# A change to a kernel

A Trainium2 kernel in raw Bass. Each change is traced through the code before it is run; then its result is given, and at the end why.

## The inputs

From the reference program:

~~~python
D_MODEL = 1024
BATCH = 1
SEQ = 512
DEPTH = 1
N_META = 16
CHUNK = 64
PAD_FRONT = (-N_META) % CHUNK
CONV_W = 4
RMS_EPS = 1e-6
L2_EPS = 1e-6
LB_FLOOR = 1e-30
A_HEADS = 4
A_DK = 128
A_DV = 128
B_HEADS = 4
B_DK = 128
B_DV = 128
C_HEADS = 4
C_DK = 64
C_DV = 128
C_GK_RANK = 16
C_GK_NORM = 16.0
BRANCH_W = 512
N_BRANCH = 3
N_GROUPS = 4
EXP_PER_GROUP = 8
EXPERT_HIDDEN = 256
TOP_K = 2
IN_SPLITS = (
    A_HEADS * A_DK,
    A_HEADS * A_DK,
    A_HEADS * A_DV,
    A_HEADS * A_DV,
    B_HEADS * (2 * B_DK + B_DV),
    B_HEADS,
    B_HEADS,
    B_HEADS * B_DV,
    C_HEADS * C_DK,
    C_HEADS * C_DK,
    C_HEADS * C_DV,
    C_GK_RANK,
    C_HEADS * C_DV,
    N_BRANCH * D_MODEL,
)
IN_COLS = sum(IN_SPLITS)
kernel_name = "hybrid_hgrn2_gdn_gla_hmoe"
~~~

The reference program's inputs, by name, type and shape:

~~~text
x: float32 [1, 512, 1024]
meta_tokens: float32 [16, 1024]
norm_mix: float32 [1, 1024]
w_in: float32 [1, 1024, 8728]
hgrn_lb_logits: float32 [1, 512]
hgrn_norm: float32 [1, 128]
gdn_conv: float32 [1, 4, 1536]
gdn_a_log: float32 [1, 4]
gdn_dt_bias: float32 [1, 4]
gdn_norm: float32 [1, 128]
gla_gk_w2: float32 [1, 16, 256]
gla_gk_b: float32 [1, 256]
gla_norm: float32 [1, 128]
w_branch: float32 [1, 3, 512, 1024]
w_out: float32 [1, 1024, 1024]
norm_ffn: float32 [1, 1024]
router_group_w: float32 [1, 1024, 4]
router_group_b: float32 [1, 4]
router_expert_w: float32 [1, 1024, 32]
router_expert_b: float32 [1, 32]
expert_w_gate: float32 [1, 4, 8, 1024, 256]
expert_w_up: float32 [1, 4, 8, 1024, 256]
expert_w_down: float32 [1, 4, 8, 256, 1024]
norm_final: float32 [1024]
~~~

## The kernel

This version passes the check below. Parts that the changes do not touch are left out, as marked.

~~~python
import numpy as np
import concourse.bass as bass
from concourse import mybir
from contextlib import ExitStack
F32 = mybir.dt.float32
I32 = mybir.dt.int32
ALU = mybir.AluOpType
ACT = mybir.ActivationFunctionType
AX = mybir.AxisListType
P = 128
D = 1024
KD = D // P
SEQ, META = 512, 16
TOK = META + SEQ
NT = SEQ // P
LEVELS = 7
PADTOK = P + SEQ
NTP = NT + 1
NB, BW = 3, 512
NG, NE, HID = 4, 8, 256
# ... lines 21 to 35 stand in the diff
K_DESC = K_E64 + NX + EXTRA
K_J = K_DESC + NE
K_I64 = K_J + 16
K_NUM = K_I64 + SLOTS
K_HALF = K_NUM + 2 * NT
KCOLS = K_HALF + 1
def constants():
# ... lines 43 to 47 left out
    for l in range(LEVELS):
        up = ((s ^ t) >> l == 1) & (s < t)
        c[:, K_UP + l * P:K_UP + (l + 1) * P] = up
        c[:, K_LOW + l * P:K_LOW + (l + 1) * P] = up.T
    n = np.arange(TOK)
    c[:, K_RESET:K_RESET + TOK] = ~((n == 0) | ((n >= META) & ((n - META) % P == 0)))
    c[:, K_E64:K_E64 + NX + EXTRA] = np.arange(NX + EXTRA) * SLOTS
# ... lines 55 to 63 stand in the diff
        self.sem, self.names, self.at, self.base = sem, names, 0, base
        self.index = {n: k + 1 for k, n in enumerate(names)}
        assert len(self.index) == len(names)
    def after(self, name, i=0):
        return self.sem, i * len(self.names) + (self.base + self.index[name])
    def rounds(self, i):
        return self.sem, i * len(self.names) + self.base
    def begin(self, engine):
        engine.nop().then_inc(self.sem, self.base)
    def did(self, name):
        assert self.names[self.at % len(self.names)] == name, (name, self.names[self.at % len(self.names)])
        self.at += 1
        return self.sem, 1
def hybrid_trunk(nc, x, meta_tokens, norm_mix, w_in, hgrn_lb_logits, hgrn_norm, gdn_conv, gdn_a_log,
# ... lines 78 to 81 left out
    with ctx:
        def sb(name, shape, dt=F32):
            return ctx.enter_context(nc.sbuf_tensor(name, shape, dt))
        sems = {}
        def sem(name):
            if name not in sems:
                sems[name] = ctx.enter_context(nc.semaphore(name))
            return sems[name]
        C = sb("C", [P, KCOLS])
        ident, inc, strict = C[:, K_ID:K_ID + P], C[:, K_INC:K_INC + P], C[:, K_STR:K_STR + P]
# ... lines 92 to 96 left out
        ones = sb("ones", [P, P])
# ... lines 98 to 103 left out
        one_c, eps_c, q_eps = col[:, 0:1], col[:, 1:2], col[:, 2:3]
        rowsT = sb("rowsT", [P, NROWS])
        gates = sb("gates", [P, NB * KD, SEQ])
        yT = sb("yT", [P, NB * BW // P, SEQ])
        ARENA = 29500
# ... lines 109 to 111 left out
        RING = 10
# ... lines 113 to 122 left out
        ps = ctx.enter_context(nc.psum_tensor("ps", [P, 8 * 512], F32))
        def bank(n, w=512):
            return ps[:, n * 512:n * 512 + w]
# ... lines 126 to 132 left out
        def over(ap, n):
            return ap.unsqueeze(1).broadcast_to([ap.shape[0], n, ap.shape[1]])
        def tiles(ap, n=NT):
            return ap.rearrange("p (n t) -> p n t", n=n)
        u2_dram = nc.dram_tensor("normed_tokens", [SEQ, D], F32).ap()
# ... lines 138 to 155 left out
        pe0 = Steps(sem("setup_pe"), ["um", "u0", "rows"] + [f"u{i}" for i in range(1, NT)] + ["small", "cols", "gcol", "gbrow"])
        act0 = Steps(sem("setup_act"), ["lnm", "rsm", "ln0", "rs0", "sq1", "ln1", "rs1", "ln2", "rs2", "sq3", "ln3", "rs3",
                                        "gk", "lb1", "lb2", "am", "ab", "e", "l", "ea", "sgm", "eg", "egl", "ekd"])
        dve0 = Steps(sem("setup_dve"), ["ones", "c1", "c2", "c3", "sqm", "sq0", "dm", "d0", "sq2", "d1", "rows", "um", "u0", "d2", "d3",
# ... lines 160 to 162 left out
        def setup_sync(sp):
            sp.dma_start(xt[:, 0, :], xv[:, 0, :]).then_inc(sem("x_loaded0"), 16)
            sp.dma_start(C[:, 0:P], consts[:, 0:P]).then_inc(sem("ident_loaded"), 16)
            for at, src in ((R_NORM, norm_mix[0].rearrange("(a b) -> a b", b=P)),
# ... lines 167 to 173 stand in the diff
            sp.dma_start(bcol[:, 0:4], gdn_a_log[0:1, :].broadcast_to([P, 4])).then_inc(sem("small_loaded"), 16)
            sp.dma_start(bcol[:, 4:8], gdn_dt_bias[0:1, :].broadcast_to([P, 4])).then_inc(sem("small_loaded"), 16)
# ... lines 176 to 180 left out
        def setup_vector(v):
            def square(name, src, r, out_):
                v.tensor_tensor_reduce(scr[0:r], src, src, 1.0, 0.0, ALU.mult, ALU.add, accum_out=out_).then_inc(*dve0.did(name))
# ... lines 184 to 186 left out
            def normed(name, lo, n, b, rows):
                v.wait_ge(*pe0.after(name))
                v.tensor_tensor(uT[:, :, lo:lo + n], ps[:, b * 512:b * 512 + KD * n].rearrange("p (k t) -> p k t", k=KD),
                                rowsT[:, R_NORM:R_NORM + KD].unsqueeze(2).broadcast_to([P, KD, n]), ALU.mult
                                ).then_inc(*dve0.did(name))
# ... lines 192 to 202 left out
            v.tensor_scalar(dmeta, ident[0:META, 0:META], ssq[0:META, 4:5], None, ALU.mult).then_inc(*dve0.did("dm"))
# ... lines 204 to 209 left out
            v.tensor_copy(rowsT[:, :], bank(6, NROWS)).then_inc(*dve0.did("rows"))
# ... lines 211 to 222 left out
            v.tensor_tensor(lbc[:, 4:8], lbc[:, 4:8], lbc[:, 8:12], ALU.mult).then_inc(*dve0.did("lb"))
# ... lines 224 to 240 left out
            v.scalar_tensor_tensor(q_dec, q_dec, 0.0, q_la, ALU.max, ALU.add).then_inc(*dve0.did("sp"))
# ... lines 242 to 303 left out
        def setup_tensor(t):
            t.wait_ge(sem("ident_loaded"), 16)
            t.wait_ge(*dve0.after("dm"))
# ... lines 307 to 309 left out
            for i in range(NT):
# ... lines 311 to 313 left out
                for k in range(KD):
                    mm = t.matmul(bank(2 * i + k // 4)[:, k % 4 * P:(k % 4 + 1) * P], xt[:, i, k * P:(k + 1) * P],
# ... lines 316 to 322 stand in the diff
            for k in range(KD):
                for lo in (0, HALF):
                    mm = t.matmul(wide(2)[0:24, lo:lo + HALF], small_w[:, k, :], uT[:, k, lo:lo + HALF],
                                  start=(k == 0), stop=(k == KD - 1))
            mm.then_inc(*pe0.did("small"))
# ... lines 328 to 335 left out
        A_R, B_R, C_R, CH = 4, 4, 2, 2
        CK = P // CH
# ... lines 338 to 372 left out
        AT = {"a": {"f": wide(0), "q": real(1), "g": real(0), "v": wide(1), "t0": real(0), "t1": real(1)},
# ... lines 374 to 383 left out
            def after(self, name):
                return self.sem, self.index[name]
            def did(self, name):
                assert self.names[self.at] == name, (name, self.names[self.at])
                self.at += 1
                return self.sem, 1
# ... lines 390 to 426 left out
        def both(names):
            return [f"{n}_{s}" for n in names for s in range(CH)]
        c_pe = Order("c_pe", [x for r in range(C_R) for x in
# ... lines 430 to 440 left out
        def c_finish_names():
            return [x for s in range(CH) for x in (f"y1_{s}", f"y_{s}")]
        c_dve = Order("c_dve", [x for r in range(C_R) for x in
                                each(r, ["k", "f", "ls", "lf", "b"]) + each(r - 1, c_finish_names() if r else []) +
# ... lines 445 to 452 stand in the diff
        a_fb, a_k, a_b, a_lf, a_tmp, a_eke = (w.take(TOK) for _ in range(6))
        a_q, a_eb, a_qe = (w.take(SEQ) for _ in range(3))
# ... lines 455 to 481 left out
        c_pm = [w.take(SEQ) for _ in range(CH)]
# ... lines 483 to 499 left out
        HP = P // 2
# ... lines 501 to 509 left out
        def gram_bank(n):
            return bank(4 + n % 2)
# ... lines 512 to 1086 left out
        def mixers_vector(v):
            def tt(q, name, out_, a_, b2, op=ALU.mult):
                v.tensor_tensor(out_, a_, b2, op).then_inc(*q.did(name))
            def pick(q, name, pm, l, src):
                v.tensor_copy(next_spare(), one_c)
                v.copy_predicated(tiles(pm), over(up(l).bitcast(I32), NT), tiles(src)).then_inc(*q.did(name))
# ... lines 1093 to 1245 left out
            for r in range(B_R):
# ... lines 1247 to 1309 left out
                for c in range(NTP):
# ... lines 1311 to 1313 left out
                    if c < NT:
                        v.wait_ge(*b_pe.after(f"S{c}.{r}"))
                        src = bank(7)[:, c % 2 * P:(c % 2 + 1) * P]
# ... lines 1317 to 1325 left out
            for r in range(C_R):
# ... lines 1327 to 1349 left out
                for l in LV:
                    if l + 1 < LEVELS:
                        diff(c_dve, c_act, c_dd, c_b, l + 1, r)
                    weigh(c_dve, c_act, c_zz, c_ee, c_k, c_q, l, r, c_pe.after(f"gr{l - 2}_{CH - 1}.{r}") if l >= 2 else None)
                    if l == 0:
# ... lines 1355 to 1360 stand in the diff
                    if l in (2, 3):
                        s = l - 2
                        v.wait_ge(*c_act.after(f"lg_{s}.{r}"))
                        v.scalar_tensor_tensor(c_sg[s], c_g[s], 0.0, c_sg[s], ALU.min, ALU.subtract).then_inc(*c_dve.did(f"tg_{s}.{r}"))
                    if l in (3, 4):
                        s = l - 3
                        v.wait_ge(*c_act.after(f"sg_{s}.{r}"))
# ... lines 1368 to 1378 stand in the diff
                    v.wait_ge(*c_pe.after(f"gr{LEVELS - 1}_{s}.{r}"))
                    v.wait_ge(*c_dve.after(f"P{LEVELS - 2}_{s}.{r}"))
                    pick(c_dve, f"P{LEVELS - 1}_{s}.{r}", c_pm[s], LEVELS - 1, gram_bank(s))
# ... lines 1382 to 1389 left out
        def tail():
            mixers_done = [c_dve.after(f"y_{CH - 1}.{C_R - 1}"), c_pe.after(f"ss_{CH - 1}.{C_R - 1}")]
            wo = arena[:, ARENA - KD * D:].rearrange("p (k c) -> p k c", k=KD)
            h = yT[:, 0:2 * NT, :].rearrange("p (i a) t -> p i (a t)", a=2)
            u2 = gates[:, 8:16, :].rearrange("p (i a) t -> p i (a t)", a=2)
            u2T = gates[:, 0:KD, :]
            wr = gates[:, 16, 0:288].rearrange("p (k c) -> p k c", k=KD)
            rb = gates[:, 16, 288:324]
# ... lines 1398 to 1413 stand in the diff
            def small(*shape):
                n = int(np.prod(shape))
                at[0] += n
                assert at[0] <= 900
                ap = rw[:, at[0] - n:at[0]]
                if len(shape) == 2:
                    return ap.rearrange("p (a b) -> p a b", a=shape[0])
                return ap
            ss2 = small(NT)
            lg = small(NT, NG + NX)
            c_w = [small(NT), small(NT)]
            def sync(sp):
# ... lines 1426 to 1431 left out
                sp.dma_start(h, x[0].rearrange("(i p) d -> p i d", p=P)).then_inc(sem("x_again"), 16)
                sp.dma_start(nf, norm_ffn[0:1, :].broadcast_to([P, D])).then_inc(sem("tail_small"), 16)
                sp.dma_start(nfin, norm_final.unsqueeze(0).broadcast_to([P, D])).then_inc(sem("tail_small"), 16)
                sp.dma_start(wr[:, :, 0:NG], router_group_w[0].rearrange("(k p) c -> p k c", p=P)).then_inc(sem("tail_small"), 16)
                sp.dma_start(wr[:, :, NG:], router_expert_w[0].rearrange("(k p) c -> p k c", p=P)).then_inc(sem("tail_small"), 16)
                sp.dma_start(rb[:, 0:NG], router_group_b[0:1, :].broadcast_to([P, NG])).then_inc(sem("tail_small"), 16)
                sp.dma_start(rb[:, NG:], router_expert_b[0:1, :].broadcast_to([P, NX])).then_inc(sem("tail_small"), 16)
            def scalar(a):
# ... lines 1440 to 1548 stand in the diff
                def tt(name, out_, a_, b_, op):
                    step(name, v.tensor_tensor(out_, a_, b_, op))
                def ts(name, out_, a_, s1, op0, s2=None, op1=None):
# ... lines 1552 to 1566 stand in the diff
                red("es", el, sel.rearrange("p i g e -> p i e g"), ALU.add)
                for n, o_, m_ in (("1", o1, m1), ("2", o2, m2)):
                    if n == "2":
                        step("n2", v.scalar_tensor_tensor(el, o1, -1e30, el, ALU.mult, ALU.add))
                    red("m" + n, m_, el, ALU.max)
                    tt("e" + n, t8, el, wide(m_, NE), ALU.is_ge)
                    tt("q" + n, t8, t8, over(DESC, NT), ALU.mult)
# ... lines 1574 to 1637 stand in the diff
            xT = [gates[:, 4 + 2 * n:6 + 2 * n, :].rearrange("p a t -> p (a t)").rearrange("p (k t) -> p k t", k=KD)
                  for n in range(2)]
            hid = [gates[:, 8, n * P:(n + 1) * P] for n in range(2)]
# ... lines 1641 to 1685 left out
            def esync(sp):
                for n in (1, 2):
                    load_weights(sp, n, n)
                def keep_rows(i):
                    sp.wait_ge(*dve2.after(f"u{i}"))
                    sp.dma_start(u2_dram[i * P:(i + 1) * P, :], u2[:, i, :]).then_inc(sem("rows_kept"), 16)
                for i in range(NT - 1):
# ... lines 1693 to 1702 stand in the diff
                    load_up(sp, e % U, e + U)
            def turn_rows(t, n):
# ... lines 1705 to 1707 left out
            def up_products(t, n, b, toks):
                w_up = weights[n][0]
                for w in range(2 if isinstance(w_up, tuple) else 1):
                    for k in range(KD):
                        for half in range(2):
                            dst = bank(2 + b)[half * SLOTS:(half + 1) * SLOTS, 0:2 * P]
                            if isinstance(w_up, tuple):
                                dst, src = dst[:, w * P:(w + 1) * P], w_up[w].rearrange("p (k h) -> p k h", k=KD)[:, k, half * P:(half + 1) * P]
                            else:
                                src = w_up.rearrange("p w (k h) -> p w k h", k=KD)[:, :, k, half * P:(half + 1) * P]
# ... lines 1718 to 1728 left out
            def etensor(t):
# ... lines 1730 to 1758 left out
                for e in range(NX):
                    if e + 2 < NX:
                        up(e + 2)
                    if e % 2 and (e + 3) // 2 < NX // 2:
# ... lines 1763 to 1768 stand in the diff
                    q.begin(a)
                def sigmoid(e):
                    a.wait_ge(*up_made.of(e))
# ... lines 1772 to 1774 left out
                def result(e):
                    a.wait_ge(*made.of(e))
# ... lines 1777 to 1783 stand in the diff
                    if e + 2 < NX:
                        sigmoid(e + 2)
                    result(e)
                    if e + U < NX:
                        load_down(a, e % U, e + U)
            def evector(v):
# ... lines 1790 to 1795 stand in the diff
                        v.wait_ge(*up_made.of(q * 2 - 3))
                    v.tensor_copy(xT[q % 2], ps[:, 0:2 * 512].rearrange("p (k t) -> p k t", k=KD)).then_inc(pair_read.sem, 1)
# ... lines 1798 to 1805 left out
                def read_hidden(e):
                    v.wait_ge(*h_turned.of(e))
# ... lines 1808 to 1815 stand in the diff
                for e in range(NX - 1):
                    if e + 2 < NX:
                        if e % 2 and (e + 3) // 2 < NX // 2:
# ... lines 1819 to 1824 stand in the diff
                g.wait_ge(*dve2.after("xo"))
                def fetch_pair(q):
                    if q >= 2:
                        g.wait_ge(*pair_turned.of(q - 2))
                    fetch_rows(g, xr[q % 2], xi[:, q:q + 1]).then_inc(sem(f"pair_x{q % 2}"), 16)
                fetch_pair(0)
                fetch_pair(1)
                g.wait_ge(*dve2.after("yi"))
# ... lines 1833 to 1897 left out
                    v.tensor_copy(xT[0], ps[:, 0:2 * 512].rearrange("p (k t) -> p k t", k=KD)).then_inc(*odve.did("T0"))
# ... lines 1899 to 1901 left out
                    v.tensor_tensor(hid[0], sgm[0], bank(2, 2 * P)[:, P:], ALU.mult).then_inc(*odve.did("h0"))
# ... lines 1903 to 1928 left out
                def normed(i):
                    v.wait_ge(*fact.after(f"rs{i}"))
                    v.scalar_tensor_tensor(h[:, i, :], h[:, i, :], ss2[:, i:i + 1], nfin, ALU.mult, ALU.mult).then_inc(*fdve.did(f"o{i}"))
# ... lines 1932 to 2001 left out
~~~

## The check

Each version is built for the chip and then run in the instruction-level simulator with its race detector on. The run must end, and the outputs must be finite and agree with the reference within bounds. A version can fail by a data race, a semaphore race, a deadlock, NaN or inf, wrong values, a read of memory that it has not written, or a refusal by the build. The simulator fills memory that was never written with NaN and refuses most reads of bytes that still belong to an earlier tile.

## Change 1, to the kernel above

~~~diff
--- before.py
+++ after.py
@@ -21,15 +21,15 @@
 NX = NG * NE
 SLOTS = 64
 EXTRA = 2 * SEQ // SLOTS
-NOWHERE = 65536.0
+NOWHERE = 4 * SEQ
 EPS = 1e-6
 LN2 = float(np.log(2.0))
 A_Q, A_F, A_I, A_G = 0, 512, 1024, 1536
 B_QKV, B_BETA, B_DECAY, B_G = 2048, 3584, 3588, 3592
 C_Q, C_K, C_V, C_GK, C_G = 4104, 4360, 4616, 5128, 5144
 GATES = 5656
-R_NORM, R_LB, R_AN, R_BN, R_CN, R_CONV, R_GKB = 0, 8, 12, 13, 14, 15, 63
-NROWS = 65
+R_NORM, R_LB, R_AN, R_BN, R_CN, R_CONV, R_GKB, R_FFN = 0, 8, 12, 13, 14, 15, 63, 65
+NROWS = R_FFN + KD
 K_ID, K_INC, K_STR, K_UP, K_LOW = 0, P, 2 * P, 3 * P, (3 + LEVELS) * P
 K_RESET = (3 + 2 * LEVELS) * P
 K_E64 = K_RESET + TOK
@@ -55,9 +55,8 @@
     c[:, K_DESC:K_DESC + NE] = NE - np.arange(NE)
     c[:, K_J:K_J + 16] = np.arange(16)
     c[:, K_I64:K_I64 + SLOTS] = np.arange(SLOTS)
-    j = np.arange(2 * NT)
-    c[:, K_NUM:K_NUM + 2 * NT] = 1 + s + (j // 2 * P + j % 2 * SEQ)
-    c[:, K_HALF] = np.arange(P) // SLOTS - 2
+    c[:, K_NUM:K_NUM + 2 * NT] = NOWHERE - (s + np.arange(2 * NT) * P)
+    c[:, K_HALF] = 2 * NOWHERE + np.arange(P) // SLOTS
     return c
 class Steps:
     def __init__(self, sem, names, base=0):
@@ -167,7 +166,8 @@
                             (R_LB, hgrn_lb_logits[0].rearrange("(a b) -> a b", b=P)),
                             (R_AN, hgrn_norm), (R_BN, gdn_norm), (R_CN, gla_norm),
                             (R_CONV, gdn_conv[0].rearrange("j (c b) -> (j c) b", b=P)),
-                            (R_GKB, gla_gk_b[0].rearrange("(a b) -> a b", b=P))):
+                            (R_GKB, gla_gk_b[0].rearrange("(a b) -> a b", b=P)),
+                            (R_FFN, norm_ffn[0].rearrange("(a b) -> a b", b=P))):
                 sp.dma_start(rowsb[at:at + src.shape[0], :], src).then_inc(sem("rows_loaded"), 16)
         def setup_late_loads(sp):
             sp.dma_start(C[:, P:], consts[:, P:]).then_inc(sem("consts_loaded"), 16)
@@ -316,7 +316,7 @@
                                   diag[:, i * P:(i + 1) * P], start=True, stop=True)
                 mm.then_inc(*pe0.did(f"u{i}"))
                 if i == 0:
-                    t.wait_ge(sem("rows_loaded"), 16 * 7)
+                    t.wait_ge(sem("rows_loaded"), 16 * 8)
                     t.transpose(bank(6, NROWS), rowsb, ident[0:NROWS, 0:NROWS]).then_inc(*pe0.did("rows"))
             t.wait_ge(*dve0.after(f"u{NT - 1}"))
             t.wait_ge(sem("small_w_loaded"), 32)
@@ -445,8 +445,8 @@
                                 each(r, ["dbm", "dbr", "d0", "q", "qe", "ke"] +
                                      [x for l in LV for x in
                                       (([f"d{l + 1}"] if l + 1 < LEVELS else []) + [f"za{l}", f"zb{l}"] +
-                                       {0: both(["Pd"]) + ["gc_0"], 1: ["gc_1"], 2: ["tg_0"], 3: ["tg_1", "g_0"], 4: ["g_1"], 5: ["S0", "S1", "S2", "S3"]}.get(l, []) +
-                                       (both([f"P{l - 1}"]) if l else []))] + both([f"P{LEVELS - 1}"]))] +
+                                       (both([f"P{l - 1}"]) if l else both(["Pd"])) +
+                                       {0: ["gc_0"], 1: ["gc_1"], 2: ["tg_0"], 3: ["tg_1", "g_0"], 4: ["g_1"], 5: ["S0", "S1", "S2", "S3"]}.get(l, []))] + both([f"P{LEVELS - 1}"]))] +
                       each(C_R - 1, c_finish_names()))
         m_dve = Order("merge_dve", [x for n in range(KD) for x in (f"ab{n}", f"s{n}")] + [x for n in range(KD) for x in (f"c{n}", f"h{n}")])
         w = Area(WORK)
@@ -1355,6 +1355,11 @@
                         for s in range(CH):
                             v.wait_ge(*c_pe.after(f"gd_{s}.{r}"))
                             tt(c_dve, f"Pd_{s}.{r}", tiles(c_pm[s]), tiles(gram_bank(s)), over(ident, NT))
+                    if l:
+                        for s in range(CH):
+                            v.wait_ge(*c_pe.after(f"gr{l - 1}_{s}.{r}"))
+                            v.wait_ge(*c_dve.after((f"P{l - 2}" if l > 1 else "Pd") + f"_{s}.{r}"))
+                            pick(c_dve, f"P{l - 1}_{s}.{r}", c_pm[s], l - 1, gram_bank(s))
                     if l in (0, 1):
                         v.wait_ge(*block_done("c", f"g{l}", r))
                         v.tensor_copy(c_g[l], real(1 - l)).then_inc(*c_dve.did(f"gc_{l}.{r}"))
@@ -1368,11 +1373,6 @@
                         tt(c_dve, f"g_{s}.{r}", c_g[s], c_g[s], c_sg[s])
                     if l == 5:
                         states(c_dve, c_pe, c_st, c_dec, r)
-                    if l:
-                        for s in range(CH):
-                            v.wait_ge(*c_pe.after(f"gr{l - 1}_{s}.{r}"))
-                            v.wait_ge(*c_dve.after((f"P{l - 2}" if l > 1 else "Pd") + f"_{s}.{r}"))
-                            pick(c_dve, f"P{l - 1}_{s}.{r}", c_pm[s], l - 1, gram_bank(s))
                     if l >= 4:
                         merged(l - 4 + (M_AT[0] if r else 0))
                 for s in range(CH):
@@ -1398,16 +1398,17 @@
             scr2 = gates[:, 18:20, :].rearrange("p a t -> p (a t)")
             nf = gates[:, 20:22, :].rearrange("p a t -> p (a t)")
             nfin = gates[:, 22:24, :].rearrange("p a t -> p (a t)")
-            pe2 = Steps(sem("router_pe"), ["o0", "o1", "o2", "o3", "T0", "o4", "o5", "T1", "o6", "o7", "T2", "T3", "lg", "rk", "tb"])
-            rt = ["lb", "gm", "lt", "ge", "gd", "gx", "og", "el", "es", "m1", "e1", "q1", "x1", "o1",
-                  "n2", "m2", "e2", "q2", "x2", "o2", "dm", "O1", "O2", "M", "rank", "cnt",
-                  "j64", "xa", "xb", "xc", "xd", "ci", "ob", "A1", "A2", "r1", "r2", "r3", "R1", "R1s", "R2", "R2s",
-                  "pos", "pi", "pa", "pm", "tm", "oh"] + [f"sl{n}" for n in range(2 * NT)] + ["tz", "tg", "tx", "xe", "xo", "xx", "ty", "yi", "jb", "jc", "jd", "ji", "ni", "gs", "gv", "w1a", "w1", "w2", "c1", "c2"]
-            rows_order = [step_ for i in range(NT) for step_ in ([f"h{2 * i}", f"h{2 * i + 1}", f"s{i}", f"ms{i}"] +
-                                                         ([f"T{i - 1}"] if i == NT - 1 else []) + [f"u{i}"] +
-                                                         ([f"T{i - 1}"] if 0 < i < NT - 1 else []))] + [f"T{NT - 1}"]
-            dve2 = Steps(sem("router_dve"), rows_order + rt)
-            act2 = Steps(sem("router_act"), [f"{s}{i}" for i in range(NT) for s in ("ln", "rs")] + ["eg", "e2"])
+            pe2 = Steps(sem("router_pe"), ["o0", "o1", "o2", "T0", "o3", "o4", "T1", "o5", "o6", "T2", "T3a", "o7", "T3b", "lg",
+                                           "rk", "ct", "tb"])
+            choose = ["sc", "lb", "gm", "lt", "gd", "gx", "og", "el", "es", "m1", "e1", "q1", "x1", "o1",
+                      "n2", "m2", "e2", "q2", "x2", "o2", "dm", "O1", "O2", "M", "num", f"u{NT - 1}"]
+            place = ["rk", "pos", "sl0", "sl1", "vi", "xe", "xo", "yi"]
+            share = ["gs", "gv", "w1a", "w1", "w2", "c1", "c2"]
+            more = [["cnt", "j64", "xa", "xb", "xc"], ["xd", "ci", "ob", "ro", "ri"], ["pi", "pa", "pm", "pd", "pg", "px", "pf"],
+                    ["sx", "jb", "jc"], ["jd", "ji", "ni", "eq", "en", "et"], ["vx", "xx", "yx"]]
+            rows_order = ["wn", "h0", "h1", "h2", "t0", "u0", "h3", "h4", "t1", "u1", "h5", "h6", "t2", "u2", "t3a", "h7", "t3b"]
+            dve2 = Steps(sem("router_dve"), rows_order + choose + place + share + [n for part in more for n in part])
+            act2 = Steps(sem("router_act"), [f"{s}{i}" for i in range(NT) for s in ("sq", "ln", "rs")] + ["eg", "e2"])
             rw = sb("rw", [P, 900])
             tile_of = gates[0:1, 16, 256:256 + EXTRA + 1].bitcast(I32)
             at = [0]
@@ -1440,109 +1441,104 @@
                 a.preload_act_table_set("natural_log_exp_and_others")
                 for i in range(NT):
                     r = ss2[:, i:i + 1]
-                    a.wait_ge(*dve2.after(f"ms{i}"))
-                    a.activation(r, r, ACT.Ln).then_inc(*act2.did(f"ln{i}"))
+                    a.wait_ge(*dve2.after(f"h{2 * i + 1}"))
+                    if i:
+                        a.wait_ge(*act2.after(f"sq{i - 1}"))
+                    a.activation(scr2, h[:, i, :], ACT.Square, accum_out=r).then_inc(*act2.did(f"sq{i}"))
+                    a.wait_ge(*act2.after(f"sq{i}"))
+                    a.activation(r, r, ACT.Ln, bias=eps_c, scale=1.0 / D).then_inc(*act2.did(f"ln{i}"))
                     a.wait_ge(*act2.after(f"ln{i}"))
                     a.activation(r, r, ACT.Exp, scale=-0.5).then_inc(*act2.did(f"rs{i}"))
                 a.wait_ge(*dve2.after("lt"))
                 a.activation(gx, lt, ACT.Exp).then_inc(*act2.did("eg"))
                 a.wait_ge(*dve2.after("dm"))
                 a.activation(e2, dm, ACT.Exp).then_inc(*act2.did("e2"))
+                a.wait_ge(*dve2.after(f"u{NT - 1}"))
+                a.dma_start(u2_dram[(NT - 1) * P:, :], u2[:, NT - 1, :]).then_inc(sem("rows_kept"), 16)
             def tensor(t):
                 t.wait_ge(*m_dve.after(f"h{KD - 1}"))
                 t.wait_ge(sem("out_w"), 16)
-                def turn_tokens(i):
-                    t.wait_ge(*dve2.after(f"u{i}"))
-                    for k in range(KD):
-                        mm = t.transpose(bank(2 * i + k // 4)[:, k % 4 * P:(k % 4 + 1) * P], u2[:, i, k * P:(k + 1) * P], ident)
-                    mm.then_inc(*pe2.did(f"T{i}"))
-                def logits(i):
-                    if i == 0:
-                        t.wait_ge(sem("tail_small"), 96)
-                    t.wait_ge(*dve2.after(f"T{i}"))
-                    for k in range(KD):
+                def turn_tokens(i, ks, name):
+                    t.wait_ge(*dve2.after(f"h{2 * i + ks[-1] // 4}"))
+                    for k in ks:
+                        mm = t.transpose(bank(2 * i + k // 4)[:, k % 4 * P:(k % 4 + 1) * P], h[:, i, k * P:(k + 1) * P], ident)
+                    mm.then_inc(*pe2.did(name))
+                def logits(i, ks, copied):
+                    t.wait_ge(*dve2.after(copied))
+                    for k in ks:
                         mm = t.matmul(bank(0)[:, i * 36:(i + 1) * 36], u2T[:, k, i * P:(i + 1) * P], wr[:, k, :],
                                       start=(k == 0), stop=(k == KD - 1))
                     return mm
-                for i in range(NT):
-                    for n in (2 * i, 2 * i + 1):
-                        for k in range(KD):
-                            mm = t.matmul(bank(n), gates[:, k, i * P:(i + 1) * P], wo[:, k, n % 2 * 512:(n % 2 + 1) * 512],
-                                          start=(k == 0), stop=(k == KD - 1))
-                        mm.then_inc(*pe2.did(f"o{n}"))
+                def out_product(n, ks):
+                    i = n // 2
+                    for k in ks:
+                        mm = t.matmul(bank(n), gates[:, k, i * P:(i + 1) * P], wo[:, k, n % 2 * 512:(n % 2 + 1) * 512],
+                                      start=(k == 0), stop=(k == KD - 1))
+                    return mm
+                every, low_half, high_half = range(KD), range(KD // 2), range(KD // 2, KD)
+                out_product(0, every).then_inc(*pe2.did("o0"))
+                out_product(1, every).then_inc(*pe2.did("o1"))
+                for i in range(1, NT - 1):
+                    out_product(2 * i, every).then_inc(*pe2.did(f"o{2 * i}"))
                     if i >= 2:
-                        logits(i - 2)
-                    if i >= 1:
-                        turn_tokens(i - 1)
-                turn_tokens(NT - 1)
-                logits(NT - 2)
-                logits(NT - 1).then_inc(*pe2.did("lg"))
+                        logits(i - 2, every, f"t{i - 2}")
+                    turn_tokens(i - 1, every, f"T{i - 1}")
+                    out_product(2 * i + 1, every).then_inc(*pe2.did(f"o{2 * i + 1}"))
+                out_product(6, every).then_inc(*pe2.did("o6"))
+                logits(1, every, "t1")
+                turn_tokens(2, every, "T2")
+                out_product(7, range(0, KD - 2))
+                turn_tokens(3, low_half, "T3a")
+                out_product(7, range(KD - 2, KD)).then_inc(*pe2.did("o7"))
+                logits(2, every, "t2")
+                turn_tokens(3, high_half, "T3b")
+                logits(3, low_half, "t3a")
+                logits(3, high_half, "t3b").then_inc(*pe2.did("lg"))
                 t.wait_ge(*dve2.after("M"))
-                for i in range(NT):
-                    dst = bank(3)[:, i * NX:(i + 1) * NX]
-                    t.matmul(dst, strict, mm_[:, i, :], start=True, stop=(i == 0))
-                    for j in range(i):
-                        t.matmul(dst, ones[:, :], mm_[:, j, :], start=False, stop=(j == i - 1))
+                rank = bank(3, NT * NX)
+                t.matmul(rank, strict, mm_, start=True, stop=False)
+                for i in range(1, NT):
+                    mm = t.matmul(rank[:, i * NX:], ones[:, :], mm_[:, 0:(NT - i) * NX], start=False, stop=(i == NT - 1))
+                mm.then_inc(*pe2.did("rk"))
                 for j in range(NT):
-                    mm = t.matmul(bank(3)[:, NT * NX:(NT + 1) * NX], ones[:, :], mm_[:, j, :], start=(j == 0), stop=(j == NT - 1))
-                mm.then_inc(*pe2.did("rk"))
+                    mm = t.matmul(bank(4, NX), ones[:, :], mm_[:, j * NX:(j + 1) * NX], start=(j == 0), stop=(j == NT - 1))
+                mm.then_inc(*pe2.did("ct"))
                 for n in range(2 * NT):
-                    t.wait_ge(*dve2.after(f"sl{n}"))
+                    t.wait_ge(*dve2.after(f"sl{n // NT}"))
                     for half in range(2):
-                        mm = t.matmul(bank(7)[half * SLOTS:(half + 1) * SLOTS, 0:NX + EXTRA], at_slot[:, n, :], at_tile[:, n, :],
+                        mm = t.matmul(bank(7)[half * SLOTS:(half + 1) * SLOTS, 0:NX], at_slot[:, n, :], numbered[:, n, :],
                                       start=(n == 0), stop=(n == 2 * NT - 1))
                 mm.then_inc(*pe2.did("tb"))
             lt, gx, og = small(NT, NG), small(NT, NG), small(NT, NG)
             t4 = small(NT, NG)
             gm, gv, m1, m2, dm, e2, mx = (small(NT) for _ in range(7))
             el, o1, o2, t8 = small(NT, NE), small(NT, NE), small(NT, NE), small(NT, NE)
-            O1, O2, mm_, rk = (gates[:, 17, n * 128:(n + 1) * 128].rearrange("p (i e) -> p i e", i=NT) for n in range(4))
+            chosen = small(2, NT * NX)
+            numbered = gates[:, 17, 0:256].rearrange("p (n e) -> p n e", n=2 * NT)
+            mm_ = gates[:, 17, 256:384]
             sel = gates[:, 16, 324:324 + 128].rearrange("p (i g e) -> p i g e", i=NT, g=NG)
-            cnt, ci, ex, ob, aa = (small(NX) for _ in range(5))
+            cnt, ci, ex, ob = (small(NX) for _ in range(4))
             j64 = small(16)
-            rows2 = small(NT, 2)
+            pos, pm, tx_ = (small(2 * NT) for _ in range(3))
             ej = small(17)
             free = arena[:, 2 * 3 * 2 * D:2 * 3 * 2 * D + 828]
             big = free[:, 0:512].rearrange("p (e j) -> p e j", j=16)
-            at_tile = free[:, 0:2 * NT * (NX + EXTRA)].rearrange("p (n j) -> p n j", n=2 * NT)
+            ranked = free[:, 512:768].rearrange("p (n e) -> p n e", n=2 * NT)
+            at_tile = free[:, 0:2 * NT * EXTRA].rearrange("p (n j) -> p n j", n=2 * NT)
             at_slot = gkT[:, 0:2 * NT * SLOTS].rearrange("p (n r) -> p n r", n=2 * NT)
             lists = gates[:, 16, :]
             xi = lists[:, 0:32].bitcast(I32)
             yi = lists[:, 32:80].bitcast(I32)
             xcol = lists[:, 80:82].bitcast(I32)
-            tz, tg, tx = (lists[:, 96 + n * 48:144 + n * 48] for n in range(3))
-            pm, tm = (lists[:, 240 + n * 8:248 + n * 8] for n in range(2))
+            vi = lists[:, 96:128].bitcast(I32)
             pint = lists[:, 280:288].bitcast(I32)
-            u2out = u2
+            WHERE = NOWHERE + SEQ - 1
             J = C[:, K_J:K_J + 16]
             DESC = C[:, K_DESC:K_DESC + NE]
-            E64 = C[:, K_E64:K_E64 + NX]
-            T64 = C[:, K_E64:K_E64 + NX + EXTRA]
-            def vector(v):
-                v.wait_ge(sem("x_again"), 16)
-                def turned(i):
-                    v.wait_ge(*pe2.after(f"T{i}"))
-                    v.tensor_copy(u2T[:, :, i * P:(i + 1) * P],
-                                  ps[:, 2 * i * 512:(2 * i + 2) * 512].rearrange("p (k t) -> p k t", k=KD)).then_inc(*dve2.did(f"T{i}"))
-                for i in range(NT):
-                    for j in range(2):
-                        hs = h[:, i, j * 512:(j + 1) * 512]
-                        v.wait_ge(*pe2.after(f"o{2 * i + j}"))
-                        v.tensor_tensor(hs, bank(2 * i + j), hs, ALU.add).then_inc(*dve2.did(f"h{2 * i + j}"))
-                    v.wait_ge(*dve2.after(f"h{2 * i + 1}"))
-                    r = ss2[:, i:i + 1]
-                    v.tensor_tensor_reduce(scr2, h[:, i, :], h[:, i, :], 1.0, 0.0, ALU.mult, ALU.add, accum_out=r).then_inc(*dve2.did(f"s{i}"))
-                    v.wait_ge(*dve2.after(f"s{i}"))
-                    v.tensor_scalar(r, r, 1.0 / D, EPS, ALU.mult, ALU.add).then_inc(*dve2.did(f"ms{i}"))
-                    if i == NT - 1:
-                        turned(i - 1)
-                    v.wait_ge(*act2.after(f"rs{i}"))
-                    if i == 0:
-                        v.wait_ge(sem("tail_small"), 96)
-                    v.scalar_tensor_tensor(u2[:, i, :], h[:, i, :], r, nf, ALU.mult, ALU.mult).then_inc(*dve2.did(f"u{i}"))
-                    if 0 < i < NT - 1:
-                        turned(i - 1)
-                turned(NT - 1)
+            I64 = C[:, K_I64:K_I64 + SLOTS]
+            NUM = C[:, K_NUM:K_NUM + 2 * NT]
+            by_expert = chosen.rearrange("p k (i e) -> p (k i) e", i=NT)
+            def small_steps(v):
                 def step(name, ins):
                     ins.then_inc(*dve2.did(name))
                     v.wait_ge(*dve2.after(name))
@@ -1552,15 +1548,50 @@
                     step(name, v.tensor_scalar(out_, a_, s1, s2, op0, op1) if op1 else v.tensor_scalar(out_, a_, s1, None, op0))
                 def red(name, out_, a_, op):
                     step(name, v.tensor_reduce(out_, a_, axis=AX.X, op=op))
+                def slots_of(name, rows, src):
+                    n = rows.stop - rows.start
+                    tt(name, at_slot[:, rows, :], over(I64, n), src[:, rows].unsqueeze(2).broadcast_to([P, n, SLOTS]), ALU.is_equal)
+                return step, tt, ts, red, slots_of
+            def vector(v):
+                v.wait_ge(sem("x_again"), 16)
+                def turned(i, half=None):
+                    lo, n = (0, KD) if half is None else (half * KD // 2, KD // 2)
+                    part = "" if half is None else "ab"[half]
+                    v.wait_ge(*pe2.after(f"T{i}{part}"))
+                    v.tensor_copy(u2T[:, lo:lo + n, i * P:(i + 1) * P],
+                                  ps[:, 2 * i * 512 + lo * P:2 * i * 512 + (lo + n) * P].rearrange("p (k t) -> p k t", k=n)
+                                  ).then_inc(*dve2.did(f"t{i}{part}"))
+                def residual(n):
+                    hs = h[:, n // 2, n % 2 * 512:(n % 2 + 1) * 512]
+                    v.wait_ge(*pe2.after(f"o{n}"))
+                    v.tensor_tensor(hs, bank(n), hs, ALU.add).then_inc(*dve2.did(f"h{n}"))
+                def normed(i):
+                    v.wait_ge(*act2.after(f"rs{i}"))
+                    v.scalar_tensor_tensor(u2[:, i, :], h[:, i, :], ss2[:, i:i + 1], nf, ALU.mult, ALU.mult).then_inc(*dve2.did(f"u{i}"))
+                v.wait_ge(sem("tail_small"), 96)
+                v.tensor_tensor(wr, wr, rowsT[:, R_FFN:R_FFN + KD].unsqueeze(2).broadcast_to([P, KD, NG + NX]), ALU.mult
+                                ).then_inc(*dve2.did("wn"))
+                residual(0)
+                residual(1)
+                for i in range(1, NT):
+                    residual(2 * i)
+                    turned(i - 1)
+                    normed(i - 1)
+                    if i == NT - 1:
+                        turned(i, 0)
+                    residual(2 * i + 1)
+                turned(NT - 1, 1)
+                step, tt, ts, red, slots_of = small_steps(v)
                 def wide(ap, n):
                     return ap.unsqueeze(2).broadcast_to([P, NT, n])
                 v.wait_ge(*pe2.after("lg"))
-                tt("lb", lg, bank(0, NT * 36).rearrange("p (i c) -> p i c", i=NT), over(rb, NT), ALU.add)
+                v.wait_ge(*act2.after(f"rs{NT - 1}"))
+                tt("sc", lg, bank(0, NT * 36).rearrange("p (i c) -> p i c", i=NT), ss2.unsqueeze(2).broadcast_to([P, NT, 36]), ALU.mult)
+                tt("lb", lg, lg, over(rb, NT), ALU.add)
                 g4, g32 = lg[:, :, 0:NG], lg[:, :, NG:].rearrange("p i (g e) -> p i g e", g=NG)
                 red("gm", gm, g4, ALU.max)
                 tt("lt", lt, g4, wide(gm, NG), ALU.subtract)
-                ts("ge", t4, lt, 0.0, ALU.is_ge)
-                tt("gd", t4, t4, over(DESC[:, 0:NG], NT), ALU.mult)
+                step("gd", v.scalar_tensor_tensor(t4, lt, 0.0, over(DESC[:, 0:NG], NT), ALU.is_ge, ALU.mult))
                 red("gx", mx, t4, ALU.max)
                 tt("og", og, t4, wide(mx, NG), ALU.is_equal)
                 tt("el", sel, g32, og.unsqueeze(3).broadcast_to([P, NT, NG, NE]), ALU.mult)
@@ -1574,64 +1605,23 @@
                     red("x" + n, mx, t8, ALU.max)
                     tt("o" + n, o_, t8, wide(mx, NE), ALU.is_equal)
                 tt("dm", dm, m2, m1, ALU.subtract)
-                for n, o_, O_ in (("1", o1, O1), ("2", o2, O2)):
-                    tt("O" + n, O_.rearrange("p i (g e) -> p i g e", g=NG), og.unsqueeze(3).broadcast_to([P, NT, NG, NE]),
-                       o_.unsqueeze(2).broadcast_to([P, NT, NG, NE]), ALU.mult)
-                tt("M", mm_, O1, O2, ALU.add)
+                for k, o_ in ((0, o1), (1, o2)):
+                    tt(f"O{k + 1}", chosen[:, k, :].rearrange("p (i g e) -> p i g e", i=NT, g=NG),
+                       og.unsqueeze(3).broadcast_to([P, NT, NG, NE]), o_.unsqueeze(2).broadcast_to([P, NT, NG, NE]), ALU.mult)
+                tt("M", mm_, chosen[:, 0, :], chosen[:, 1, :], ALU.add)
+                tt("num", numbered, by_expert, NUM.unsqueeze(2).broadcast_to([P, 2 * NT, NX]), ALU.mult)
+                normed(NT - 1)
                 v.wait_ge(*pe2.after("rk"))
-                step("rank", v.tensor_copy(rk, bank(3, NT * NX).rearrange("p (i e) -> p i e", i=NT)))
-                step("cnt", v.tensor_copy(cnt, bank(3)[:, NT * NX:(NT + 1) * NX]))
-                ts("j64", j64, J, float(SLOTS), ALU.mult)
-                tt("xa", big, cnt.unsqueeze(2).broadcast_to([P, NX, 16]), over(j64, NX), ALU.subtract)
-                ts("xb", big, big, 0.0, ALU.is_gt)
-                red("xc", ex, big, ALU.add)
-                ts("xd", ex, ex, 1.0, ALU.max, -1.0, ALU.add)
-                step("ci", v.tensor_tensor_scan(ci, ones[:, 0:NX], ex, 0.0, ALU.mult, ALU.add))
-                tt("ob", ob, ci, ex, ALU.subtract)
-                ts("A1", aa, ob, float(SLOTS), ALU.mult, float((NX - 1) * SLOTS), ALU.add)
-                tt("A2", aa, aa, E64, ALU.subtract)
-                ts("r1", sel.rearrange("p i g e -> p i (g e)"), rk, float(SLOTS), ALU.is_ge)
-                selr = sel.rearrange("p i g e -> p i (g e)")
-                tt("r2", selr, selr, over(aa, NT), ALU.mult)
-                tt("r3", rk, rk, over(E64, NT), ALU.add)
-                tt("R1", rk, rk, selr, ALU.add)
-                tt("R1s", O1, O1, rk, ALU.mult)
-                tt("R2", O2, O2, rk, ALU.mult)
-                red("R2s", rows2[:, :, 0], O1, ALU.add)
-                red("pos", rows2[:, :, 1], O2, ALU.add)
-                pos = rows2.rearrange("p i k -> p (i k)")
-                step("pi", v.tensor_copy(pint, pos))
-                ts("pa", pint, pint, SLOTS - 1, ALU.bitwise_and)
-                step("pm", v.tensor_copy(pm, pint))
-                tt("tm", tm, pos, pm, ALU.subtract)
-                tt("oh", at_tile, over(T64, 2 * NT), tm.unsqueeze(2).broadcast_to([P, 2 * NT, NX + EXTRA]), ALU.is_equal)
-                for n in range(2 * NT):
-                    v.tensor_scalar(at_slot[:, n, :], C[:, K_I64:K_I64 + SLOTS], pm[:, n:n + 1], C[:, K_NUM + n:K_NUM + n + 1],
-                                    ALU.is_equal, ALU.mult).then_inc(*dve2.did(f"sl{n}"))
+                tt("rk", ranked.rearrange("p (k i) e -> p k (i e)", k=2), chosen, over(bank(3, NT * NX), 2), ALU.mult)
+                red("pos", pos, ranked, ALU.add)
+                for k in range(2):
+                    slots_of(f"sl{k}", slice(k * NT, (k + 1) * NT), pos)
                 v.wait_ge(*pe2.after("tb"))
-                held = bank(7, NX + EXTRA)
-                ts("tz", tz, held, 0.0, ALU.is_equal, NOWHERE, ALU.mult)
-                ts("tg", tg, held, float(SEQ) + 0.5, ALU.is_ge, -float(SEQ), ALU.mult)
-                step("tx", v.scalar_tensor_tensor(tx, held, -1.0, tg, ALU.add, ALU.add))
-                tt("xe", xi[0:SLOTS, 0:NX // 2], tx[0:SLOTS, 0:NX:2], tz[0:SLOTS, 0:NX:2], ALU.add)
-                tt("xo", xi[SLOTS:P, 0:NX // 2], tx[SLOTS:P, 1:NX:2], tz[SLOTS:P, 1:NX:2], ALU.add)
-                tt("xx", xi[:, NX // 2:], tx[:, NX:], tz[:, NX:], ALU.add)
-                step("ty", v.scalar_tensor_tensor(tx, held, 2.0, tz, ALU.mult, ALU.add))
-                ts("yi", yi[:, :], tx, C[:, K_HALF:K_HALF + 1], ALU.add)
-                tt("jb", big, J.unsqueeze(1).broadcast_to([P, NX, 16]), ci.unsqueeze(2).broadcast_to([P, NX, 16]), ALU.is_ge)
-                red("jc", ej[:, 0:16], big.rearrange("p e j -> p j e"), ALU.add)
-                ts("jd", ej[:, 0:16], ej[:, 0:16], float(NX - 1), ALU.min)
-                step("ji", v.tensor_copy(tile_of[:, 0:16], ej[0:1, 0:16]))
-                step("ni", v.tensor_copy(tile_of[:, 16:17], ci[0:1, NX - 1:NX]))
-                v.wait_ge(*act2.after("eg"))
-                red("gs", gv, gx, ALU.add)
-                step("gv", v.reciprocal(gv, gv))
-                v.wait_ge(*act2.after("e2"))
-                ts("w1a", m1, e2, 1.0, ALU.add)
-                step("w1", v.reciprocal(m1, m1))
-                tt("w2", m2, e2, m1, ALU.mult)
-                tt("c1", c_w[0], m1, gv, ALU.mult)
-                tt("c2", c_w[1], m2, gv, ALU.mult)
+                held = bank(7, NX)
+                ts("vi", vi, held, -1.0, ALU.mult, float(NOWHERE), ALU.add)
+                ts("xe", xi[0:SLOTS, 0:NX // 2], vi[0:SLOTS, 0:NX:2], WHERE, ALU.bitwise_and)
+                ts("xo", xi[SLOTS:P, 0:NX // 2], vi[SLOTS:P, 1:NX:2], WHERE, ALU.bitwise_and)
+                ts("yi", yi[:, 0:NX], held, -2.0, ALU.mult, C[:, K_HALF:K_HALF + 1], ALU.add)
             for e, f in (("sync", sync), ("scalar", scalar), ("vector", vector), ("tensor", tensor)):
                 programs[e].append(f)
             xr = [gates[:, 2 * n:2 * n + 2, :].rearrange("p a t -> p (a t)") for n in range(2)]
@@ -1693,10 +1683,9 @@
                     keep_rows(i)
                 sp.wait_ge(*pe2.after("o7"))
                 load_weights(sp, 3, 3)
-                keep_rows(NT - 1)
                 load_weights(sp, 4, 4)
                 sp.wait_ge(sem("rows_kept"), 16 * NT)
-                sp.wait_ge(*pe2.after(f"T{NT - 1}"))
+                sp.wait_ge(*pe2.after("T3b"))
                 load_weights(sp, 5, 5)
                 for e in range(NX - U):
                     sp.wait_ge(*up_made.of(e))
@@ -1763,6 +1752,13 @@
                         turn((e + 3) // 2)
                     if e + 1 < NX:
                         turn_hidden(e + 1)
+                    if e == 6:
+                        t.wait_ge(*dve2.after("et"))
+                        for n in range(2 * NT):
+                            for half in range(2):
+                                mm = t.matmul(bank(5)[half * SLOTS:(half + 1) * SLOTS, 256:256 + EXTRA], at_slot[:, n, :], at_tile[:, n, :],
+                                              start=(n == 0), stop=(n == 2 * NT - 1))
+                        mm.then_inc(sem("extra_table"), 1)
                     down(e)
             def escalar(a):
                 for q in (sig_made, y_read):
@@ -1777,7 +1773,6 @@
                     if e >= YR:
                         a.wait_ge(sem(f"expert_stored{e % YR}"), e // YR * 16)
                     a.activation(yr[e % YR], bank(6 + e % 2), ACT.Copy).then_inc(y_read.sem, 1)
-                a.wait_ge(*dve2.after("ni"))
                 sigmoid(0)
                 sigmoid(1)
                 for e in range(NX):
@@ -1790,6 +1785,56 @@
                 for q in (pair_read, gated, hidden_made, hT_read):
                     q.begin(v)
                 v.wait_ge(sem("rows_kept"), 16 * NT)
+                step, tt, ts, red, slots_of = small_steps(v)
+                def weights_of_choices():
+                    v.wait_ge(*act2.after("eg"))
+                    red("gs", gv, gx, ALU.add)
+                    step("gv", v.reciprocal(gv, gv))
+                    v.wait_ge(*act2.after("e2"))
+                    ts("w1a", m1, e2, 1.0, ALU.add)
+                    step("w1", v.reciprocal(m1, m1))
+                    tt("w2", m2, e2, m1, ALU.mult)
+                    tt("c1", c_w[0], m1, gv, ALU.mult)
+                    tt("c2", c_w[1], m2, gv, ALU.mult)
+                def extra_tiles():
+                    v.wait_ge(*pe2.after("ct"))
+                    step("cnt", v.tensor_copy(cnt, bank(4, NX)))
+                    ts("j64", j64, J, float(SLOTS), ALU.mult)
+                    tt("xa", big, cnt.unsqueeze(2).broadcast_to([P, NX, 16]), over(j64, NX), ALU.subtract)
+                    ts("xb", big, big, 0.0, ALU.is_gt)
+                    red("xc", ex, big, ALU.add)
+                def first_extra_tile():
+                    ts("xd", ex, ex, 1.0, ALU.max, -1.0, ALU.add)
+                    step("ci", v.tensor_tensor_scan(ci, ones[:, 0:NX], ex, 0.0, ALU.mult, ALU.add))
+                    tt("ob", ob, ci, ex, ALU.subtract)
+                    tt("ro", ranked, by_expert, over(ob, 2 * NT), ALU.mult)
+                    red("ri", tx_, ranked, ALU.add)
+                def extra_places():
+                    step("pi", v.tensor_copy(pint, pos))
+                    ts("pa", pint, pint, SLOTS - 1, ALU.bitwise_and)
+                    step("pm", v.tensor_copy(pm, pint))
+                    tt("pd", pos, pos, pm, ALU.subtract)
+                    step("pg", v.scalar_tensor_tensor(tx_, pos, 1.0 / SLOTS, tx_, ALU.mult, ALU.add))
+                    ts("px", pos, pos, 0.0, ALU.is_gt)
+                    tt("pf", tx_, tx_, pos, ALU.mult)
+                def extra_slots():
+                    slots_of("sx", slice(0, 2 * NT), pm)
+                    tt("jb", big, J.unsqueeze(1).broadcast_to([P, NX, 16]), ci.unsqueeze(2).broadcast_to([P, NX, 16]), ALU.is_ge)
+                    red("jc", ej[:, 0:16], big.rearrange("p e j -> p j e"), ALU.add)
+                def extra_owners():
+                    ts("jd", ej[:, 0:16], ej[:, 0:16], float(NX - 1), ALU.min)
+                    step("ji", v.tensor_copy(tile_of[:, 0:16], ej[0:1, 0:16]))
+                    step("ni", v.tensor_copy(tile_of[:, 16:17], ci[0:1, NX - 1:NX]))
+                    j1 = over(J, 2 * NT)
+                    ts("eq", tx_, tx_, -1.0, ALU.add)
+                    tt("en", at_tile, j1, tx_.unsqueeze(2).broadcast_to([P, 2 * NT, EXTRA]), ALU.is_equal)
+                    tt("et", at_tile, at_tile, NUM.unsqueeze(2).broadcast_to([P, 2 * NT, EXTRA]), ALU.mult)
+                def extra_lists():
+                    v.wait_ge(sem("extra_table"), 1)
+                    held_x = bank(5)[:, 256:256 + EXTRA]
+                    ts("vx", vi[:, 0:EXTRA], held_x, -1.0, ALU.mult, float(NOWHERE), ALU.add)
+                    ts("xx", xi[:, NX // 2:], vi[:, 0:EXTRA], WHERE, ALU.bitwise_and)
+                    ts("yx", yi[:, NX:], held_x, -2.0, ALU.mult, C[:, K_HALF:K_HALF + 1], ALU.add)
                 def read_pair(q):
                     v.wait_ge(*pair_turned.of(q))
                     if q >= 2:
@@ -1808,8 +1853,11 @@
                     if e >= 2:
                         v.wait_ge(*made.of(e - 2))
                     v.tensor_copy(hT[e % 2], bank(4 + e % 2, P)).then_inc(hT_read.sem, 1)
+                weights_of_choices()
                 read_pair(0)
+                extra_tiles()
                 read_pair(1)
+                first_extra_tile()
                 hidden(0)
                 hidden(1)
                 read_hidden(0)
@@ -1819,6 +1867,14 @@
                             read_pair((e + 3) // 2)
                         hidden(e + 2)
                     read_hidden(e + 1)
+                    if e == 0:
+                        extra_places()
+                    if e == 1:
+                        extra_slots()
+                    if e == 2:
+                        extra_owners()
+                    if e == 8:
+                        extra_lists()
             def egpsimd(g):
                 g.wait_ge(*pe2.after("lg"))
                 g.wait_ge(sem("rows_kept"), 16 * NT)
~~~

### Trace

1. Hunks, in order.
 - Constants: `NOWHERE` 65536 → 2048; `R_FFN`=65, `NROWS`=73; new `K_NUM`, `K_HALF` values.
 - Setup: eighth row load, and `rows_loaded` 16*7 → 16*8.
 - c mixer: `P{l-1}` picks move ahead of `gc/tg/g/S`, in names and in code.
 - Tail names: `pe2`, `dve2`, `act2` rewritten.
 - Tail scalar: Square on ACT into `scr2`, last `u2` row stored by ACT.
 - Tail tensor: transposes read `h`, split T3a/T3b in banks 6 and 7, ranks in bank 3, counts in bank 4, table in bank 7.
 - Tail vector: router weights scaled, logits scaled, new slot lists.
 - Experts: `keep_rows(NT-1)` and the ACT wait on `ni` go; extra-tile work moves into `evector`; a table in bank 5 columns 256:272 at e==6.

2. Rows. The old tuple has R_NORM, R_LB, R_AN, R_BN, R_CN, R_CONV, R_GKB: seven. With R_FFN there are eight DMAs, 128 = 16*8. `bank(6, NROWS)` holds 73 of 512 columns. `rowsT[p, 65+k]` becomes norm_ffn[k*128+p], which matches `wr` in "(k p) c -> p k c". SBUF, visible parts per partition: arena 118000, gates 49152, yT 24576, C 2849*4=11396, rw 3600, ones 512, rowsT 292, in all 207528 bytes against about 208 KiB. The omitted tensors prevent a total; growth is 32 bytes for `rowsT` and at most another small amount for `rowsb`.

3. c mixer order. At l=0 the code does Pd_0, Pd_1, gc_0; the names agree. At l=3: P2_0, P2_1, tg_1, g_0; agree. At l=5: P4_0, P4_1, S0..S3; agree. P{l-1} waits for gr{l-1}, whose inputs za/zb{l-1} were issued one trip earlier. PE's c order is left out, so a hidden dependence of gr4 on S cannot be inspected; nothing printed makes one.

4. `dve2` order by hand. wn, h0, h1; i=1: h2, t0, u0, h3; i=2: h4, t1, u1, h5; i=3: h6, t2, u2, t3a, h7; t3b. This is `rows_order`. Then sc ... M, num, u3, rk, pos, sl0, sl1, vi, xe, xo, yi agree. `evector` gives gs..c2, cnt..xc, xd..ri, pi..pf at e==0, sx, jb, jc at 1, jd..et at 2, vx, xx, yx at 8; agree. `pe2`: o0 o1 o2 T0 o3 o4 T1 o5 o6 T2 T3a o7 T3b lg rk ct tb; agree.

5. Can the tail deadlock? T0 waits h1; T1 waits h3, after t0, which T0 releases; logits(0) waits t0. T3a waits h6, released by o6. DVE's t3a precedes h7, and PE issues T3a before it finishes o7. T3b waits h7. ACT's sq3 waits h7, and u3 waits rs3. No cycle.

6. Does `turned(3, 0)` overwrite what o7 still needs? It writes `gates[:, 0:4, 384:512]`. PE has done k=0..5 before T3a, and the Trainium skill's TensorE page says matmuls complete in program order. The remaining k=6,7 read other rows. The bank is 6 for the copy and 7 for o7, so that suspicion closes in both memories.

7. Square and scale. `sq{i}` waits for h{2i+1}; later ones also for sq{i-1}. Ln uses bias `eps_c` and scale 1/D, so `ss2` becomes the inverse RMS. Logits are h·(norm*wr), multiplied by `ss2` at "sc" after an rs3 wait. Same value as before. DVE waits `tail_small` 96 = six loads before "wn"; PE reaches `wr` only after t0.

8. Ranks. The first matmul covers 128 columns with start; i=1 adds tiles 0..2 to 1..3, i=2 adds 0..1 to 2..3, i=3 adds 0 to 3. Columns stay inside the started group in bank 3. Counts use bank 4 after t2. The vector multiply has one PSUM input only.

9. Lists. With v = token + 512k, held = 2048-v, so vi = v. WHERE = 2559 = 2048+511 drops the 512 bit and gives the token. Empty gives 2048, out of range for 512 rows as 65536 was. yi = 4096+half-2*held = 2v+half, equal to the old 2*held+half-2. Empty yields 4096+half, beyond 2048 rows. The bound in the store is left out, but these are its kind of index.

10. Extra tiles. pos=70: pm=6, pos becomes 64, tx = 1+ob, flag 1, minus 1 gives ob. The old path gave NX+ob for the same case. pos=20: tx becomes 0, then -1, no match. `big` is read by jc before `at_tile` overwrites it. `ranked` is at 512:768 of 828. `at_slot` is rewritten at sx after DVE waited for tb.

11. `small` count: 156+48+16+28+128+256+128+16+24+17 = 817, under 900 unless unseen calls add over 83. `wr`, `lists` and `pint` overlap only after lg. The u3 store on ACT plus three on SP make `rows_kept` 64, the value waited for by all. `load_weights(4)` no longer follows the u3 wait; its address is left out, so whether it touches `nf` or `scr2` is not decidable.

12. Who covers the late lists? PE at e==6 waits "et", so everything ACT reads after made.of(31) follows ni. DVE writes xx and yx at e==8 before hidden(11), so made.of(31) follows them as well. During the main loop GpSimd reads only columns below 16 and 32, disjoint from `xi[:, 16:]` and `yi[:, 32:]`.

13. Bank 4: "cnt" is read before hidden(0), so turn_hidden(0) comes later. Bank 5: PE at e=6 has turned hidden 7, which DVE reads by `bank(4 + e % 2, P)` = bank 5. It then waits only "et", set at DVE e==2, and writes columns 256:272. read_hidden(7) may be running. Columns 0:128 and 256:272 are disjoint, and later transposes clear bits but not data. The PSUM page nevertheless calls a TensorE write with a VectorE read in one bank and quadrant a collision. This is a real exposure if the detector models banks; a byte-range detector sees none.

14. Is DVE's later read of bank 5 exposed? At e==8 read_hidden(9) is done, and turn_hidden(11) needs hidden(11), issued at DVE e=9. `extra_table` >= 1 orders the product. This one closes.

15. Weighing. Order, arithmetic, names and buffers agree everywhere printed. The riskiest new access is the bank 5 product beside read_hidden(7). Its columns are disjoint, closed for bytes by `256:256 + EXTRA`, yet not closed for the bank. The kernel's own halves `bank(7)[:, c % 2 * P:...]` hint at shared-bank double buffering but do not prove it. A pass is forecast, with a bank conflict (B) as the main alternative and the unseen slot 4 address next.

Verdict before the run: it passes the check (chance of passing: 63 in 100).

### Result

The version failed with a data race.

~~~text
PsumBankConflict: PSUM bank conflict (core 0): DVE READ(ps) and the earlier PE WRITE(ps) both use PSUM bank 5, partitions 0-31, and nothing orders them: the earlier instruction is PE instruction #2733 and engine DVE is only synchronized with PE instructions through #2718.
Prior Instruction I-7017 :  PE Matmult out=[dt.float32@ps_set+2816:[[4096, 64], [1, 16]]] in=[dt.float32@arena_set+12400:[[29500, 128], [1, 16]], dt.float32@gkT_set+448:[[528, 128], [1, 64]]] start_tensor_calc=False stop_tensor_calc=True tile_size=(128, 64) tile_position=(0, 0) 
Current Instruction I-3409 : DVE TensorCopy wait:S[expert_out]>=7 out=[dt.float32@gates_set+4736:[[12288, 128], [1, 128]]] in=[dt.float32@ps_set+2560:[[4096, 128], [1, 128]]]  update:S[expert_hT_read]++1
~~~

## Trying a fix

Step 13 found this fault. Prior I-7017 is PE #2733, the table product in bank 5 (2816 = 5*512 + 256); current I-3409 is read_hidden(7) at ps 2560. DVE knows PE only through #2718, before the product, so the product must precede turn_hidden(7).

~~~diff
--- before.py
+++ after.py
@@ -1751,6 +1751,4 @@
                     if e % 2 and (e + 3) // 2 < NX // 2:
                         turn((e + 3) // 2)
-                    if e + 1 < NX:
-                        turn_hidden(e + 1)
                     if e == 6:
                         t.wait_ge(*dve2.after("et"))
@@ -1760,4 +1758,6 @@
                                               start=(n == 0), stop=(n == 2 * NT - 1))
                         mm.then_inc(sem("extra_table"), 1)
+                    if e + 1 < NX:
+                        turn_hidden(e + 1)
                     down(e)
             def escalar(a):
~~~

PE now finishes the table before the transpose whose signal releases read_hidden(7). Bank 5's previous reader, read_hidden(5), is likely awaited by down(5), which needs its hT, though that wait is left out. The transposes write columns 0:128 and keep the table's data. "et" needs nothing from PE beyond hidden 3, so no cycle arises. The remaining risk is a later fault that the stop hid. Chance of passing: 85 in 100.

The patched version passed the check.

The run confirms the new order in the simulator; the patched version was not run on a chip. The patch cures the fault: the transposes' signal now follows the product. "so the product must precede turn_hidden(7)" is too strong: a wait for `read_hidden(7)` before the product would also serve. The wait of `down(5)` was a guess at left-out lines.

## Why change 1 failed

The rule that decides is that two engines' accesses to one PSUM bank and quadrant need an order between them, whichever columns they touch. It comes from the checker's own wording, and the Trainium skill's PSUM page agrees: overlapping accesses raise `PSUM_COLLISION` and the reader mostly gets wrong data. On a chip the copy can come out wrong whenever the two overlap in time.

Before the change, no such product stood between a turn and its copy in the expert loop.

The trace in hindsight. Step 13 found the exact pair and cited the PSUM rule. Step 15 then forecast a pass on the thought that a detector may compare only bytes. That was assumed: nothing printed says so, and the rule goes by bank and quadrant, so disjoint columns could not close it.

Step 15 also leaned on `bank(7)[:, c % 2 * P:(c % 2 + 1) * P]` as a hint that banks are shared in halves. Those halves say nothing about which waits order them.

What the printed code showed beforehand is that the product followed `turn_hidden(e + 1)` with only `dve2.after("et")` between them, a wait that DVE satisfies on its trip 2.

The recounts of 207528 bytes, 817 columns of `rw`, eight row loads, and the name orders of step 4 hold. Step 14 is right that the later table read is ordered; it does not help the earlier copy.

To carry over. When a matmul group is slipped into unused columns of a bank that another engine reads or writes, look for an order against each of that engine's accesses to the same bank and quadrant: a wait that puts the access before the group, or a signal given after the group that the access waits for. Disjoint columns do not order PE against DVE.
